# A change to a kernel

A Trainium2 kernel in Tile for eight cores. Each change is traced through the code before it is run; then its result is given, and at the end why.

## The inputs

From the reference program:

~~~python
D_MODEL = 1024
BATCH = 1
SEQ = 1024
DEPTH = 1
D_CONV = D_MODEL
CONV_WIDTH = 3
N_HEADS = 16
HEAD_DIM = 64
D_ATTN = N_HEADS * HEAD_DIM
ATTN_PATTERNS = ((128, 1), (512, 4), (2048, 16))
QB = 128
IN_COLS = 4 * D_CONV + 4 * D_ATTN + 2 * D_MODEL
EPS = 1e-6
kernel_name = "hybrid_gated_shortconv_dilated_alibi_attn"
_drawn_inputs = setup_float32
def setup_float32(seed: int = 0) -> dict:
    key = jax.random.key(0)
    ks = jax.random.split(key, 10)
    f32 = jnp.float32
    x = jax.random.normal(ks[0], (BATCH, SEQ, D_MODEL), f32)
    norm_g = 1.0 + 0.02 * jax.random.normal(ks[1], (DEPTH, D_MODEL), f32)
    w_in = jax.random.normal(ks[2], (DEPTH, D_MODEL, IN_COLS), f32) * D_MODEL ** -0.5
    b_merge = 0.01 * jax.random.normal(ks[3], (DEPTH, 2 * D_MODEL), f32)
    conv_w = jax.random.normal(ks[4], (DEPTH, CONV_WIDTH, D_CONV), f32) * CONV_WIDTH ** -0.5
    w_out_conv = jax.random.normal(ks[5], (DEPTH, D_CONV, D_MODEL), f32) * D_CONV ** -0.5
    w_out_attn = jax.random.normal(ks[6], (DEPTH, D_ATTN, D_MODEL), f32) * D_ATTN ** -0.5
    w_o = jax.random.normal(ks[7], (DEPTH, D_MODEL, D_MODEL), f32) * D_MODEL ** -0.5
    final_g = 1.0 + 0.02 * jax.random.normal(ks[8], (D_MODEL,), f32)
    return {"x": x, "norm_g": norm_g, "w_in": w_in, "b_merge": b_merge,
            "conv_w": conv_w, "w_out_conv": w_out_conv, "w_out_attn": w_out_attn,
            "w_o": w_o, "final_g": final_g}
def setup_float32(seed=0):
    import zlib
    import numpy as np
    out = dict(_drawn_inputs(seed))
    spreads = {}
    factors = {'norm_g': 3.994, 'b_merge': 29.547, 'final_g': 8.952}
    for name, (base, spread) in spreads.items():
        noise = np.random.default_rng([zlib.crc32(name.encode()), seed]).standard_normal(out[name].shape)
        drawn = base * np.exp(spread * noise) if base else spread * noise
        out[name] = __import__('jax').numpy.asarray(drawn.astype(out[name].dtype))
    for name, factor in factors.items():
        out[name] = (out[name] * factor).astype(out[name].dtype)
    return out
def setup_inputs():
    return {k: jnp.asarray(v).astype(jnp.bfloat16) for k, v in setup_float32(0).items()}
~~~

## The kernel

This version passes the check below.

~~~python
import numpy as np
import concourse.bass as bass
from concourse import mybir
from concourse.libnrt import PhysicalAddress
from concourse.replica_groups import get_dma_mask_from_physical
AF = mybir.ActivationFunctionType
ALU = mybir.AluOpType
BF = mybir.dt.bfloat16
F32 = mybir.dt.float32
G8 = [list(range(8))]
EPS = 1e-6
NEG = -1.0e30
ALL = ("core_a", "core_b", "hbm")
def input_shard_spec():
    return {"conv_w": (None, None, ALL), "x": (None, ALL, None)}
def _tables():
    q = np.arange(128)[:, None]
    j = np.arange(1024)[None, :]
    delta = q + 896 - j
    c = np.zeros(delta.shape, np.int64)
    for window, d in ((128, 1), (512, 4), (2048, 16)):
        c += (delta >= 0) & (delta % d == 0) & (delta <= window)
    logc = np.where(c > 0, np.log(np.maximum(c, 1).astype(np.float64)), NEG).astype(np.float32)
    slopes = np.exp2(-8.0 * np.arange(1, 17) / 16).astype(np.float32)
    sl = np.zeros((128, 16), np.float32)
    sl[:, :] = -slopes[None, :]
    return logc, sl, np.eye(128, dtype=np.float32)
def kernel(tc, ins, outs):
    nc = tc.nc
    logc_np, sl_np, eye_np = _tables()
    logc_d = nc.inline_tensor(logc_np)
    sl_d = nc.inline_tensor(sl_np)
    eye_d = nc.inline_tensor(eye_np)
    x, w_in = ins["x"][0], ins["w_in"][0]
    out = outs[0][0]
    with (
        tc.sbuf_pool(name="const", bufs=1) as cp,
        tc.sbuf_pool(name="work", bufs=2) as wp,
        tc.psum_pool(name="pp", bufs=2) as pp,
        tc.psum_pool(name="ps", bufs=1) as ps,
    ):
        uh = [cp.tile([128, 8, 4, 128], BF, name=f"uh{i}") for i in range(2)]
        rb = cp.tile([128, 8, 128], BF, name="rb")
        ra = cp.tile([128, 8, 128], BF, name="ra")
        rg = cp.tile([128, 8, 2, 128], BF, name="rg")
        with tc.collective(
            replica_groups=G8,
            shared_outs=[uh[0][:], uh[1][:], rb[:], ra[:], rg[:]],
            sems=6,
        ) as cc:
            _body(tc, nc, cc, cp, wp, pp, ps, ins, x, w_in, out, eye_d, sl_d, logc_d, uh, rb, ra, rg)
def _body(tc, nc, cc, cp, wp, pp, ps, ins, x, w_in, out, eye_d, sl_d, logc_d, uh, rb, ra, rg):
    xo = cp.tile([128, 1024], BF, name="xo")
    nc.sync.dma_start(out=xo[:], in_=x[:, :])
    ng = cp.tile([128, 1024], BF, name="ng")
    nc.scalar.dma_start(out=ng[:], in_=ins["norm_g"].broadcast_to((128, 1024)))
    eye = cp.tile([128, 128], F32, name="eye")
    nc.scalar.dma_start(out=eye[:], in_=eye_d[:, :])
    pid = nc.sync.partition_id()
    wvz = cp.tile([128, 8, 256], BF, name="wvz")
    wst = {g: cp.tile([128, 8, 128], BF, name=f"w{g}")[:] for g in (0, 1, 2, 3, 4, 5, 8, 9)}
    wst[6] = wvz[:, :, 0:128]
    wst[7] = wvz[:, :, 128:256]
    def load_w(g):
        return nc.sync.dma_start(
            out=wst[g],
            in_=w_in[:, bass.ds(pid * 128 + g * 1024, 128)].rearrange("(k p) c -> p k c", p=128),
        )
    load_w(4)
    load_w(5)
    idn = cp.tile([128, 128], BF, name="idn")
    nc.vector.tensor_copy(idn[:], eye[:])
    warm = cp.tile([128, 512], BF, name="warm")
    nc.gpsimd.memset(warm[:], 0.0)
    mhalf = cp.tile([128, 1], F32, name="mhalf")
    nc.gpsimd.memset(mhalf[:], -0.5)
    wps = pp.tile([128, 512], F32, name="mm")
    for _ in range(14):
        nc.tensor.matmul(wps[:], warm[:, 0:128], warm[:], start=True, stop=True)
    ss = cp.tile([128, 1], F32, name="ss")
    rs = cp.tile([128, 1], F32, name="rs")
    junk = wp.tile([128, 1024], BF, name="junk")
    nc.scalar.activation(junk[:], xo[:], AF.Square, scale=1.0 / 32, accum_out=ss[:])
    xs = cp.tile([128, 1024], BF, name="xs")
    nc.vector.tensor_tensor(xs[:], xo[:], ng[:], ALU.mult)
    nc.vector.tensor_scalar(ss[:], ss[:], EPS, None, ALU.add)
    nc.gpsimd.tensor_tensor(rs[:], ss[:], mhalf[:], ALU.pow)
    nc.vector.tensor_scalar(xs[:], xs[:], rs[:], None, ALU.mult)
    triggers = []
    for hf in range(2):
        tp = ps.tile([128, 4, 128], BF, name=("pt", "o")[hf])
        for k in range(4):
            kk = hf * 4 + k
            nc.tensor.transpose(tp[:, k, :], xs[:, kk * 128 : (kk + 1) * 128], idn[:])
        us = cp.tile([128, 4, 128], BF, name=f"us{hf}")
        (nc.vector.tensor_copy, nc.scalar.copy)[hf](us[:], tp[:])
        inc = cc.remote_dma_broadcast_einops(
            uh[hf][:], us[:], remote_sem=cc.sems[hf], repeat="R p k s -> S p R k s"
        )
        triggers.append(cc.last_trigger)
        cc.wait_inc(cc.sems[hf], inc, acquire=[uh[hf][:]])
    with tc.issue_after(triggers[1].ins):
        nc.gpsimd.memset(wvz[:, 0:1, 0:2], 0.0)
    gate = load_w(6)
    with tc.issue_after(gate.ins):
        load_w(7)
        nsl = cp.tile([128, 2], F32, name="nsl")
        nc.sync.dma_start(out=nsl[:], in_=sl_d[:, bass.ds(pid * 2, 2)])
        logc = cp.tile([128, 1024], F32, name="logc")
        nc.sync.dma_start(out=logc[:], in_=logc_d[:, :])
        cw = cp.tile([128, 3], BF, name="cw")
        nc.sync.dma_start(out=cw[:], in_=ins["conv_w"][0].rearrange("t p -> p t"))
        bm = cp.tile([128, 2], BF, name="bm")
        for t in range(2):
            nc.sync.dma_start(
                out=bm[:, t : t + 1],
                in_=ins["b_merge"][0][bass.ds(pid * 128 + t * 1024, 128)].rearrange("(p o) -> p o", o=1),
            )
        for g in (2, 0, 3, 1, 8, 9):
            load_w(g)
        wo = []
        for n in ("w_out_attn", "w_out_conv", "w_o"):
            t = cp.tile([128, 8, 1024], BF, name=n)
            nc.sync.dma_start(out=t[:], in_=ins[n][0].rearrange("(k p) e -> p k e", p=128))
            wo.append(t)
        woa, woc, wof = wo
        fg = cp.tile([128, 1024], BF, name="fg")
        nc.sync.dma_start(out=fg[:], in_=ins["final_g"][:].unsqueeze(0).broadcast_to((128, 1024)))
    delta = wp.tile([128, 1024], F32, name="lg0")
    nc.gpsimd.iota(delta[:], [[-1, 1024]], base=896, channel_multiplier=1, allow_small_or_imprecise_dtypes=True)
    bias = []
    for h in range(2):
        b = cp.tile([128, 1024], F32, name=f"bias{h}")
        nc.vector.scalar_tensor_tensor(b[:], delta[:], nsl[:, h : h + 1], logc[:], ALU.mult, ALU.add)
        bias.append(b)
    cwf = cp.tile([128, 3], F32, name="cwf")
    nc.vector.tensor_copy(cwf[:], cw[:])
    bmh = cp.tile([128, 2], F32, name="bmh")
    nc.vector.tensor_scalar(bmh[:], bm[:], 0.5, None, ALU.mult)
    def ut(k, r0, r1):
        return uh[k // 4][:, r0:r1, k % 4, :]
    qT = cp.tile([128, 1024], BF, name="qT")
    kT = cp.tile([128, 1024], BF, name="kT")
    pq = ps.tile([128, 1024], F32, name="s0")
    pk = ps.tile([128, 1024], F32, name="s1")
    for k0 in (0, 4):
        for p, g in ((pq, 4), (pk, 5)):
            for hf in range(2):
                for k in range(k0, k0 + 4):
                    nc.tensor.matmul(
                        p[:, hf * 512 : (hf + 1) * 512],
                        wst[g][:, k, :],
                        ut(k, hf * 4, hf * 4 + 4),
                        start=k == 0,
                        stop=k == 7,
                    )
    nc.scalar.activation(qT[:], pq[:], AF.Copy, scale=0.125)
    nc.vector.tensor_copy(kT[:], pk[:])
    vb = cp.tile([128, 8, 128], BF, name="vb")
    sz = cp.tile([128, 8, 128], BF, name="sz")
    for i in range(0, 8, 2):
        p = pp.tile([128, 2, 256], F32, name="mm")
        for j in range(2):
            for k in range(8):
                nc.tensor.matmul(
                    p[:, j, :], uh[k // 4][:, i + j, k % 4, :], wvz[:, k, :], start=k == 0, stop=k == 7
                )
        nc.vector.tensor_copy(vb[:, i : i + 2, :], p[:, :, 0:128])
        th = wp.tile([128, 2, 128], BF, name="th")
        nc.scalar.activation(th[:], p[:, :, 128:256], AF.Tanh, scale=0.5)
        nc.vector.scalar_tensor_tensor(sz[:, i : i + 2, :], th[:], 1.0, p[:, :, 128:256], ALU.add, ALU.mult)
    ogT = cp.tile([128, 8, 128], BF, name="ogT")
    def attn(qb):
        n = (qb + 1) * 128
        qs = slice(qb * 128, n)
        og = wp.tile([128, 128], BF, name="og")
        for h in range(2):
            hs = slice(h * 64, (h + 1) * 64)
            s = ps.tile([128, 1024], F32, name=f"s{h}")
            for c0 in range(0, n, 512):
                c1 = min(c0 + 512, n)
                nc.tensor.matmul(s[:, c0:c1], qT[hs, qs], kT[hs, c0:c1], start=True, stop=True)
            lg = wp.tile([128, 1024], F32, name=f"lg{h}")
            m = wp.tile([128, 1], F32, name=f"m{h}")
            nc.vector.tensor_tensor_reduce(
                lg[:, :n], s[:, :n], bias[h][:, 896 - qb * 128 : 1024], -1.0, 3.0e38, ALU.add, ALU.min, m[:]
            )
            p = wp.tile([128, 1024], BF, name=f"p{h}")
            den = wp.tile([128, 1], F32, name=f"den{h}")
            nc.scalar.activation(p[:, :n], lg[:, :n], AF.Exp, bias=m[:], scale=-1.0, accum_out=den[:])
            rden = wp.tile([128, 1], F32, name=f"rden{h}")
            nc.vector.reciprocal(rden[:], den[:])
            pt = ps.tile([128, 1024], BF, name="pt")
            for kb in range(qb + 1):
                ks = slice(kb * 128, (kb + 1) * 128)
                nc.tensor.transpose(pt[:, ks], p[:, ks], idn[:])
            pts = wp.tile([128, 1024], BF, name=f"pts{h}")
            (nc.vector.tensor_copy, nc.scalar.copy)[h](pts[:, :n], pt[:, :n])
            o = ps.tile([128, 64], F32, name="o")
            for kb in range(qb + 1):
                ks = slice(kb * 128, (kb + 1) * 128)
                nc.tensor.matmul(o[:], pts[:, ks], vb[:, kb, hs], start=kb == 0, stop=kb == qb)
            nc.vector.scalar_tensor_tensor(og[:, hs], o[:], rden[:], sz[:, qb, hs], ALU.mult, ALU.mult)
        ot = ps.tile([128, 128], BF, name="o")
        nc.tensor.transpose(ot[:], og[:], idn[:])
        nc.scalar.activation(ogT[:, qb, :], ot[:], AF.Copy, scale=0.5)
    for qb in range(7, -1, -1):
        attn(qb)
    inc = cc.remote_dma_broadcast_einops(rb[:], ogT[:], remote_sem=cc.sems[2], rearrange="R p S s -> S p R s")
    cc.wait_inc(cc.sems[2], inc, acquire=[rb[:]])
    def proj(g, hf):
        p = pp.tile([128, 512], F32, name="mm")
        for k in range(8):
            nc.tensor.matmul(p[:], wst[g][:, k, :], ut(k, hf * 4, hf * 4 + 4), start=k == 0, stop=k == 7)
        return p
    sa = cp.tile([128, 8, 128], BF, name="sa")
    sg = cp.tile([128, 8, 2, 128], BF, name="sg")
    u = cp.tile([128, 1026], BF, name="u")
    nc.gpsimd.memset(u[:, 0:2], 0.0)
    for hf in range(2):
        sl = slice(hf * 512, (hf + 1) * 512)
        cgs = wp.tile([128, 512], BF, name="cgs")
        nc.scalar.copy(cgs[:], proj(2, hf)[:])
        nc.vector.tensor_tensor(u[:, 2 + hf * 512 : 514 + hf * 512], proj(0, hf)[:], cgs[:], ALU.mult)
        b0 = hf * 512
        cv = wp.tile([128, 512], F32, name="cv")
        nc.gpsimd.tensor_scalar(cv[:], u[:, b0 : b0 + 512], cwf[:, 0:1], None, ALU.mult)
        for t in (1, 2):
            nc.vector.scalar_tensor_tensor(
                cv[:], u[:, b0 + t : b0 + t + 512], cwf[:, t : t + 1], cv[:], ALU.mult, ALU.add
            )
        pz = proj(3, hf)
        th2 = wp.tile([128, 512], F32, name="th2")
        nc.scalar.activation(th2[:], pz[:], AF.Tanh, scale=0.5)
        szc = wp.tile([128, 512], F32, name="szc")
        nc.vector.scalar_tensor_tensor(szc[:], th2[:], 1.0, pz[:], ALU.add, ALU.mult)
        nc.vector.scalar_tensor_tensor(cv[:], szc[:], 0.5, cv[:], ALU.mult, ALU.mult)
        pb = proj(1, hf)
        nc.vector.tensor_tensor(
            sa[:, hf * 4 : hf * 4 + 4, :],
            pb[:].rearrange("p (a b) -> p a b", a=4),
            cv[:].rearrange("p (a b) -> p a b", a=4),
            ALU.mult,
        )
    inc = cc.remote_dma_broadcast_einops(ra[:], sa[:], remote_sem=cc.sems[3], rearrange="R p S s -> S p R s")
    cc.wait_inc(cc.sems[3], inc, acquire=[ra[:]])
    for hf in range(2):
        for t, g in enumerate((8, 9)):
            pg = proj(g, hf)
            th3 = wp.tile([128, 512], BF, name="th3")
            nc.scalar.activation(th3[:], pg[:], AF.Tanh, bias=bmh[:, t : t + 1], scale=0.5)
            nc.vector.tensor_scalar(
                sg[:, hf * 4 : hf * 4 + 4, t, :],
                th3[:].rearrange("p (a b) -> p a b", a=4),
                0.5,
                0.5,
                ALU.mult,
                ALU.add,
            )
    inc = cc.remote_dma_broadcast_einops(
        rg[:].rearrange("p r t s -> p r (t s)"),
        sg[:].rearrange("p r t s -> p r (t s)"),
        remote_sem=cc.sems[4],
        rearrange="R p S s -> S p R s",
    )
    cc.wait_inc(cc.sems[4], inc, acquire=[rg[:]])
    def ymm(w, src, name):
        y = ps.tile([128, 8, 128], F32, name=name)
        for m_ in range(8):
            for k in range(8):
                nc.tensor.matmul(
                    y[:, m_, :], w[:, k, m_ * 128 : (m_ + 1) * 128], src[:, k, :], start=k == 0, stop=k == 7
                )
        return y
    ya = ymm(woa, rb, "s0")
    ga = cp.tile([128, 8, 128], F32, name="ga")
    nc.vector.tensor_tensor(ga[:], ya[:], rg[:, :, 1, :], ALU.mult)
    yc = ymm(woc, ra, "s1")
    gc = cp.tile([128, 8, 128], F32, name="gc")
    mg = cp.tile([128, 8, 128], BF, name="mg")
    for c in range(4):
        cs = slice(c * 2, c * 2 + 2)
        nc.vector.tensor_tensor(gc[:, cs, :], yc[:, cs, :], rg[:, cs, 0, :], ALU.mult)
        nc.vector.tensor_tensor(mg[:, cs, :], ga[:, cs, :], gc[:, cs, :], ALU.add)
    fs = cp.tile([128, 2], F32, name="fs")
    zs = []
    for e in range(2):
        es = slice(e * 512, (e + 1) * 512)
        z = ps.tile([128, 512], F32, name=("pt", "o")[e])
        nc.tensor.matmul(z[:], idn[:], xo[:, es], start=True, stop=False)
        for k in range(8):
            nc.tensor.matmul(z[:], mg[:, k, :], wof[:, k, es], start=False, stop=k == 7)
        junk2 = wp.tile([128, 512], BF, name="junk2")
        nc.scalar.activation(junk2[:], z[:], AF.Square, scale=1.0 / 32, accum_out=fs[:, e : e + 1])
        zs.append(z)
    zg = cp.tile([128, 512], F32, name="zg")
    nc.vector.tensor_tensor(zg[:], zs[0][:], fg[:, 0:512], ALU.mult)
    nc.vector.scalar_tensor_tensor(fs[:, 0:1], fs[:, 0:1], EPS, fs[:, 1:2], ALU.add, ALU.add)
    fr = cp.tile([128, 1], F32, name="fr")
    nc.gpsimd.tensor_tensor(fr[:], fs[:, 0:1], mhalf[:], ALU.pow)
    yo = cp.tile([128, 1024], BF, name="yo")
    nc.scalar.activation(yo[:, 0:512], zg[:], AF.Copy, scale=fr[:])
    nc.vector.scalar_tensor_tensor(yo[:, 512:1024], zs[1][:], fr[:], fg[:, 512:1024], ALU.mult, ALU.mult)
    oa = [t[:].rearrange("p a k s -> p (a k s)").rearrange("p (r e) -> p r e", r=4) for t in uh]
    for arm in tc.SwitchCoreId([mybir.EngineType.Pool], n=128):
        me = arm.logical % 8
        pa = arm.pa
        dst = next(
            c
            for c in (PhysicalAddress.from_phys(pa.phys - pa.phys % 8 + i, pa.node_id) for i in range(8))
            if c.to_logical() % 8 == 0
        )
        mask = 0xFFFF if dst.phys == pa.phys else get_dma_mask_from_physical(pa.phys, dst.phys)
        cc.remote_dma(
            oa[me // 4][:, me % 4, :], yo[:], remote_sem=cc.sems[5], pid=dst.pnc, routing_id=dst.rid, dma_engine_mask=mask
        )
        if me == 0:
            cc.wait_inc(cc.sems[5], 4 * 16 + 4 * 8, acquire=[uh[0][:], uh[1][:]])
    with tc.If(pid == 0):
        for i in range(2):
            nc.sync.dma_start(
                out=out[i * 512 : (i + 1) * 512, :].rearrange("(r p) e -> p r e", p=128), in_=oa[i]
            )
~~~

## The check

Each version is built for the chip and then run in the instruction-level simulator with its race detector on. The run must end, and the outputs must be finite and agree with the reference within bounds. A version can fail by a data race, a semaphore race, a deadlock, NaN or inf, wrong values, a read of memory that it has not written, or a refusal by the build. The simulator fills memory that was never written with NaN and refuses most reads of bytes that still belong to an earlier tile. Tile gives a tile its slot at its first write; tiles of one tag take their slots in the order in which the code first writes them, while other ready work may be reordered; a deadlock over slots is found when the kernel is built.

## Change 1, to the kernel above

~~~diff
--- before.py
+++ after.py
@@ -39,14 +39,14 @@
         tc.psum_pool(name="pp", bufs=2) as pp,
         tc.psum_pool(name="ps", bufs=1) as ps,
     ):
-        uh = [cp.tile([128, 8, 4, 128], BF, name=f"uh{i}") for i in range(2)]
+        uh = [cp.tile([128, 8, 2, 128], BF, name=f"uh{i}") for i in range(4)]
         rb = cp.tile([128, 8, 128], BF, name="rb")
         ra = cp.tile([128, 8, 128], BF, name="ra")
         rg = cp.tile([128, 8, 2, 128], BF, name="rg")
         with tc.collective(
             replica_groups=G8,
-            shared_outs=[uh[0][:], uh[1][:], rb[:], ra[:], rg[:]],
-            sems=6,
+            shared_outs=[*(t[:] for t in uh), rb[:], ra[:], rg[:]],
+            sems=15,
         ) as cc:
             _body(tc, nc, cc, cp, wp, pp, ps, ins, x, w_in, out, eye_d, sl_d, logc_d, uh, rb, ra, rg)
 def _body(tc, nc, cc, cp, wp, pp, ps, ins, x, w_in, out, eye_d, sl_d, logc_d, uh, rb, ra, rg):
@@ -68,6 +68,7 @@
         )
     load_w(4)
     load_w(5)
+    load_w(6)
     idn = cp.tile([128, 128], BF, name="idn")
     nc.vector.tensor_copy(idn[:], eye[:])
     warm = cp.tile([128, 512], BF, name="warm")
@@ -75,7 +76,7 @@
     mhalf = cp.tile([128, 1], F32, name="mhalf")
     nc.gpsimd.memset(mhalf[:], -0.5)
     wps = pp.tile([128, 512], F32, name="mm")
-    for _ in range(14):
+    for _ in range(10):
         nc.tensor.matmul(wps[:], warm[:, 0:128], warm[:], start=True, stop=True)
     ss = cp.tile([128, 1], F32, name="ss")
     rs = cp.tile([128, 1], F32, name="rs")
@@ -83,27 +84,26 @@
     nc.scalar.activation(junk[:], xo[:], AF.Square, scale=1.0 / 32, accum_out=ss[:])
     xs = cp.tile([128, 1024], BF, name="xs")
     nc.vector.tensor_tensor(xs[:], xo[:], ng[:], ALU.mult)
-    nc.vector.tensor_scalar(ss[:], ss[:], EPS, None, ALU.add)
+    nc.gpsimd.tensor_scalar(ss[:], ss[:], EPS, None, ALU.add)
     nc.gpsimd.tensor_tensor(rs[:], ss[:], mhalf[:], ALU.pow)
     nc.vector.tensor_scalar(xs[:], xs[:], rs[:], None, ALU.mult)
     triggers = []
-    for hf in range(2):
-        tp = ps.tile([128, 4, 128], BF, name=("pt", "o")[hf])
-        for k in range(4):
-            kk = hf * 4 + k
+    for j in range(4):
+        tp = ps.tile([128, 2, 128], BF, name=("pt", "o", "s0", "s1")[j])
+        for k in range(2):
+            kk = j * 2 + k
             nc.tensor.transpose(tp[:, k, :], xs[:, kk * 128 : (kk + 1) * 128], idn[:])
-        us = cp.tile([128, 4, 128], BF, name=f"us{hf}")
-        (nc.vector.tensor_copy, nc.scalar.copy)[hf](us[:], tp[:])
+        us = cp.tile([128, 2, 128], BF, name=f"us{j}")
+        (nc.vector.tensor_copy, nc.scalar.copy)[j % 2](us[:], tp[:])
         inc = cc.remote_dma_broadcast_einops(
-            uh[hf][:], us[:], remote_sem=cc.sems[hf], repeat="R p k s -> S p R k s"
+            uh[j][:], us[:], remote_sem=cc.sems[j], repeat="R p k s -> S p R k s"
         )
         triggers.append(cc.last_trigger)
-        cc.wait_inc(cc.sems[hf], inc, acquire=[uh[hf][:]])
-    with tc.issue_after(triggers[1].ins):
-        nc.gpsimd.memset(wvz[:, 0:1, 0:2], 0.0)
-    gate = load_w(6)
+        cc.wait_inc(cc.sems[j], inc, acquire=[uh[j][:]])
+    with tc.issue_after(triggers[-1].ins):
+        nc.gpsimd.memset(wvz[:, 0:1, 128:130], 0.0)
+    gate = load_w(7)
     with tc.issue_after(gate.ins):
-        load_w(7)
         nsl = cp.tile([128, 2], F32, name="nsl")
         nc.sync.dma_start(out=nsl[:], in_=sl_d[:, bass.ds(pid * 2, 2)])
         logc = cp.tile([128, 1024], F32, name="logc")
@@ -138,15 +138,15 @@
     bmh = cp.tile([128, 2], F32, name="bmh")
     nc.vector.tensor_scalar(bmh[:], bm[:], 0.5, None, ALU.mult)
     def ut(k, r0, r1):
-        return uh[k // 4][:, r0:r1, k % 4, :]
+        return uh[k // 2][:, r0:r1, k % 2, :]
     qT = cp.tile([128, 1024], BF, name="qT")
     kT = cp.tile([128, 1024], BF, name="kT")
     pq = ps.tile([128, 1024], F32, name="s0")
     pk = ps.tile([128, 1024], F32, name="s1")
-    for k0 in (0, 4):
+    for k0 in (0, 2, 4, 6):
         for p, g in ((pq, 4), (pk, 5)):
             for hf in range(2):
-                for k in range(k0, k0 + 4):
+                for k in range(k0, k0 + 2):
                     nc.tensor.matmul(
                         p[:, hf * 512 : (hf + 1) * 512],
                         wst[g][:, k, :],
@@ -163,7 +163,7 @@
         for j in range(2):
             for k in range(8):
                 nc.tensor.matmul(
-                    p[:, j, :], uh[k // 4][:, i + j, k % 4, :], wvz[:, k, :], start=k == 0, stop=k == 7
+                    p[:, j, :], uh[k // 2][:, i + j, k % 2, :], wvz[:, k, :], start=k == 0, stop=k == 7
                 )
         nc.vector.tensor_copy(vb[:, i : i + 2, :], p[:, :, 0:128])
         th = wp.tile([128, 2, 128], BF, name="th")
@@ -206,8 +206,8 @@
         nc.scalar.activation(ogT[:, qb, :], ot[:], AF.Copy, scale=0.5)
     for qb in range(7, -1, -1):
         attn(qb)
-    inc = cc.remote_dma_broadcast_einops(rb[:], ogT[:], remote_sem=cc.sems[2], rearrange="R p S s -> S p R s")
-    cc.wait_inc(cc.sems[2], inc, acquire=[rb[:]])
+    inc = cc.remote_dma_broadcast_einops(rb[:], ogT[:], remote_sem=cc.sems[4], rearrange="R p S s -> S p R s")
+    cc.wait_inc(cc.sems[4], inc, acquire=[rb[:]])
     def proj(g, hf):
         p = pp.tile([128, 512], F32, name="mm")
         for k in range(8):
@@ -242,8 +242,8 @@
             cv[:].rearrange("p (a b) -> p a b", a=4),
             ALU.mult,
         )
-    inc = cc.remote_dma_broadcast_einops(ra[:], sa[:], remote_sem=cc.sems[3], rearrange="R p S s -> S p R s")
-    cc.wait_inc(cc.sems[3], inc, acquire=[ra[:]])
+    inc = cc.remote_dma_broadcast_einops(ra[:], sa[:], remote_sem=cc.sems[5], rearrange="R p S s -> S p R s")
+    cc.wait_inc(cc.sems[5], inc, acquire=[ra[:]])
     for hf in range(2):
         for t, g in enumerate((8, 9)):
             pg = proj(g, hf)
@@ -260,10 +260,10 @@
     inc = cc.remote_dma_broadcast_einops(
         rg[:].rearrange("p r t s -> p r (t s)"),
         sg[:].rearrange("p r t s -> p r (t s)"),
-        remote_sem=cc.sems[4],
+        remote_sem=cc.sems[6],
         rearrange="R p S s -> S p R s",
     )
-    cc.wait_inc(cc.sems[4], inc, acquire=[rg[:]])
+    cc.wait_inc(cc.sems[6], inc, acquire=[rg[:]])
     def ymm(w, src, name):
         y = ps.tile([128, 8, 128], F32, name=name)
         for m_ in range(8):
@@ -301,23 +301,27 @@
     yo = cp.tile([128, 1024], BF, name="yo")
     nc.scalar.activation(yo[:, 0:512], zg[:], AF.Copy, scale=fr[:])
     nc.vector.scalar_tensor_tensor(yo[:, 512:1024], zs[1][:], fr[:], fg[:, 512:1024], ALU.mult, ALU.mult)
-    oa = [t[:].rearrange("p a k s -> p (a k s)").rearrange("p (r e) -> p r e", r=4) for t in uh]
+    oa = [t[:].rearrange("p a k s -> p (a k s)").rearrange("p (r e) -> p r e", r=2) for t in uh]
+    def chip_core(pa, rank):
+        cores = (PhysicalAddress.from_phys(pa.phys - pa.phys % 8 + i, pa.node_id) for i in range(8))
+        return next(c for c in cores if c.to_logical() % 8 == rank)
+    def mask_of(src, dst):
+        return 0xFFFF if src.phys == dst.phys else get_dma_mask_from_physical(src.phys, dst.phys)
     for arm in tc.SwitchCoreId([mybir.EngineType.Pool], n=128):
         me = arm.logical % 8
-        pa = arm.pa
-        dst = next(
-            c
-            for c in (PhysicalAddress.from_phys(pa.phys - pa.phys % 8 + i, pa.node_id) for i in range(8))
-            if c.to_logical() % 8 == 0
-        )
-        mask = 0xFFFF if dst.phys == pa.phys else get_dma_mask_from_physical(pa.phys, dst.phys)
+        dst = chip_core(arm.pa, 0)
         cc.remote_dma(
-            oa[me // 4][:, me % 4, :], yo[:], remote_sem=cc.sems[5], pid=dst.pnc, routing_id=dst.rid, dma_engine_mask=mask
+            oa[me // 2][:, me % 2, :],
+            yo[:],
+            remote_sem=cc.sems[7 + me],
+            pid=dst.pnc,
+            routing_id=dst.rid,
+            dma_engine_mask=mask_of(arm.pa, dst),
         )
         if me == 0:
-            cc.wait_inc(cc.sems[5], 4 * 16 + 4 * 8, acquire=[uh[0][:], uh[1][:]])
+            for r in range(8):
+                n = mask_of(chip_core(arm.pa, r), dst).bit_count()
+                cc.wait_inc(cc.sems[7 + r], n, acquire=[oa[r // 2][:, r % 2, :]])
     with tc.If(pid == 0):
-        for i in range(2):
-            nc.sync.dma_start(
-                out=out[i * 512 : (i + 1) * 512, :].rearrange("(r p) e -> p r e", p=128), in_=oa[i]
-            )
+        for r in range(8):
+            nc.sync.dma_start(out=out[r * 128 : (r + 1) * 128, :], in_=oa[r // 2][:, r % 2, :])
~~~

### Trace

1. Hunks in order.
   - `uh` becomes four tiles `[128, 8, 2, 128]`; `sems` goes from 6 to 15.
   - `load_w(6)` moves early, on the sync queue, into `wvz[:, :, 0:128]`.
   - The warm matmul count is 10.
   - The EPS add on `ss` moves to GpSimd.
   - The transpose loop has four trips, over tags `pt`, `o`, `s0`, `s1`, sems 0-3 and tiles `us0`-`us3`.
   - The gate memset is at `wvz[:, 0:1, 128:130]`; the gate load is 7.
   - `ut`, the q/k loop and the v matmul index `uh` by `k // 2`, `k % 2`.
   - The rb, ra and rg broadcasts use sems 4, 5 and 6.
   - The gather to core 0 uses one semaphore per sender, 7 to 14, with eight waits and eight output DMAs.

2. Space and semaphore count. The old `uh` took 2 × 8·4·128·2 = 16384 bytes per partition; the new takes 4 × 8·2·128·2 = 16384. `us` was 2 × 1024 bytes and is now 4 × 512. Semaphore indices run 0-3, 4, 5, 6, then `7 + me` with me at most 7, so 14 is the highest of 15. No index is shared by two uses.

3. Early `load_w(6)`. Does anything later overwrite its bytes? The memset moved to columns 128:130, which belong to `wst[7] = wvz[:, :, 128:256]`. The load for g=6 writes columns 0:128 of every k. The memset's two columns are overwritten by `gate = load_w(7)`, a write after a write that Tile orders. Columns 0:128 and 128:256 are therefore both filled with weights before `wvz[:, k, :]` is read.

4. Could the gate form a cycle? `load_w(7)` waits for the memset, which is issued behind `triggers[-1]` on GpSimd. The last trigger needs `us3`, which needs the transposes, `xs`, `idn` and `rs`. Those need `xo`, `ng` and `eye`, all queued earlier than the gate: `xo` is first on sync, `ng` and `eye` are on scalar. Nothing upstream needs a load behind the gate. If a wait for sems[0] sits between two triggers on a queue, every core has already issued its trigger 0 by then, so the waits resolve in the order 0, 1, 2, 3. No cycle appears.

5. `nc.gpsimd.tensor_scalar(ss[:], ss[:], EPS, None, ALU.add)`: the operand is `[128, 1]` fp32 in SBUF, written by the ScalarE accumulator. GpSimd may read SBUF, and the kernel already uses this instruction for `cv`. The next Pool instruction, the `pow`, reads `ss` on the same partitions, so each Q7 core reads what it wrote itself; Tile also sees the read-after-write. `rs` then feeds VectorE through a Tile semaphore. Legal and ordered.

6. PSUM slots. `s0` and `s1` are sized by `[128, 1024]` fp32, two banks each; `pt`, `o` and two `mm` slots take one each: 8 banks in all, unchanged. First trip, j=0: `tp` in `pt`, transposes kk = 0, 1, VectorE copy. Trip j=2: `tp` in `s0`, kk = 4, 5, VectorE. Last trip, j=3: `s1`, kk = 6, 7, ScalarE. `pq` and `pk` are the next tiles of `s0` and `s1` and are first written after those copies release the slots. Does `pq` need its slot before `tp` frees it? Its own inputs need `uh[0]`, and `us2`'s copy does not depend on `pq`, so there is no slot cycle. The VectorE and ScalarE copies read different banks.

7. Transposes write bf16 to PSUM in unit-step rows of 128 elements, starting at 0 and 256 bytes. The PSUM page of the Trainium skill says 2-byte transposes write pairs as 4-byte words, correct where runs are even and aligned. Both conditions hold, and nothing accumulates there.

8. Broadcast data. `us{j}[:, k, :]` holds feature block 2j+k for the core's 128 rows. It lands in `uh[j][:, R, k, :]`. `ut(k, ...)` reads `uh[k // 2][:, r0:r1, k % 2, :]`: k=0 gives uh[0] slot 0, k=3 gives uh[1] slot 1, k=7 gives uh[3] slot 1. The v matmul uses the same mapping. Each read follows `cc.wait_inc(cc.sems[j], inc, acquire=[uh[j][:]])`.

9. The q/k loop. k0 takes 0, 2, 4, 6 with two k each, so k covers 0..7 once per bank. Four groups are open at once: `pq` halves and `pk` halves, 2048 bytes each and therefore in four distinct banks. `start=k == 0` is the first matmul in each, so no zero region clears another group's bits.

10. The final layout. `oa[j]` flattens 8·2·128 = 2048 elements into r=2, e=1024. Rank 0 goes to oa[0] row 0, rank 3 to oa[1] row 1, rank 7 to oa[3] row 1. The output reads `oa[r // 2][:, r % 2, :]` into rows r·128..r·128+127. The old form sent rank 4i+r to rows i·512 + r·128, so the result is the same. Shapes are `[128, 1024]` on both sides.

11. Are the counts right? The sender uses `mask_of(arm.pa, dst)`, and the receiver recomputes `mask_of(chip_core(arm.pa, r), dst)`. `chip_core` walks the eight physical cores of the same chip and picks logical rank r, the same formula as for `dst`. For r=0 source equals destination, giving 0xFFFF and 16. The old total 4·16 + 4·8 = 96 fits four senders at 16 and four at 8, which is what a popcount per mask gives if the masks have 16 bits within one half and 8 across. The body of `get_dma_mask_from_physical` is not printed. Each semaphore now has one sender and is awaited at that sender's full count, so no other sender's increment can meet the wait; the DMA page of the Trainium skill advises one semaphore per in-flight transfer.

12. May a remote write reach core 0's `uh` while core 0 still reads it? A sender's `yo` needs its `mg`, hence `rg` from core 0. Core 0 sends `rg` only after `sg` is complete, after `proj(8)` and `proj(9)`. Its `rb` and `ra` sends, also needed, follow the q/k, v and other `proj` reads through data. Every `uh` tile's last reader on core 0 is thus upstream of any sender's `yo`. Splitting `uh` does not alter that chain.

13. Do the narrower acquires cover the output reads? The eight slices `oa[r // 2][:, r % 2, :]` tile all four buffers, and each output DMA reads exactly one acquired slice. The waits sit in the me == 0 arm on Pool; the output DMAs follow on sync under `tc.If(pid == 0)`, ordered by Tile through the acquired bytes. Whether `acquire` takes a sliced view is decided in builder code that is not printed; the printed remote write already takes such a slice as its destination.

14. Weighing: indices, counts, slots and banks all close. The riskiest new access is the output DMA reading `oa[r // 2][:, r % 2, :]` after a wait on only its own semaphore; `cc.wait_inc(cc.sems[7 + r], n, acquire=[oa[r // 2][:, r % 2, :]])` closes it. What doubt remains lies in the unseen mask helper and the sliced acquire. A pass is the forecast.

Verdict before the run: it passes the check (chance of passing: 84 in 100).

### Result

The version passed the check.

## Why change 1 passed

A near version was refused by the build:

~~~text
AssertionError: tensor_scalar on nc.gpsimd: op0=add and op1=pow must each be one of bypass, add, subtract, mult, max, min, is_equal, is_gt, is_ge, is_le, is_lt, the Pool engine's TENSOR_SCALAR op set (neuron-cc: NCC_IXCG966 "Instruction engine check failed (Pool)"; a bit-vector op pair is a Vector-engine-only form there, NCC_IBIR766). not_equal and the bit-vector ops run on nc.vector.tensor_scalar; divide, pow, mod and abs_max on neither engine's tensor_scalar
~~~

From that version to this one:

~~~diff
--- before.py
+++ after.py
@@ -85,5 +85,6 @@
     xs = cp.tile([128, 1024], BF, name="xs")
     nc.vector.tensor_tensor(xs[:], xo[:], ng[:], ALU.mult)
-    nc.gpsimd.tensor_scalar(rs[:], ss[:], EPS, -0.5, ALU.add, ALU.pow)
+    nc.gpsimd.tensor_scalar(ss[:], ss[:], EPS, None, ALU.add)
+    nc.gpsimd.tensor_tensor(rs[:], ss[:], mhalf[:], ALU.pow)
     nc.vector.tensor_scalar(xs[:], xs[:], rs[:], None, ALU.mult)
     triggers = []
~~~

The place closest to breaking is the EPS step that this change moves to GpSimd. The near version fused it with the power in one instruction: `nc.gpsimd.tensor_scalar(rs[:], ss[:], EPS, -0.5, ALU.add, ALU.pow)`. The build refused that: its message says each of `op0` and `op1` must be in the Pool engine's TENSOR_SCALAR set, names `op1=pow`, and adds that pow runs on neither engine's `tensor_scalar`. This rule comes from the message.

The passing version splits the work. `nc.gpsimd.tensor_scalar(ss[:], ss[:], EPS, None, ALU.add)` uses only add, which the message lists. `nc.gpsimd.tensor_tensor(rs[:], ss[:], mhalf[:], ALU.pow)` takes the power as a `tensor_tensor`, outside that rule, with -0.5 read from `mhalf`, which was filled earlier by a memset. `ss`, `mhalf` and `rs` are all `[128, 1]` from partition 0, so in the power each Q7 core reads only what it wrote itself.

The gather holds for a separate reason: each sender has its own semaphore, and every output DMA reads exactly one slice named in `acquire=[oa[r // 2][:, r % 2, :]]`, so that read itself carries the wait.

The trace in hindsight. Step 5 decided it, though it argued legality from `cv`, whose operation is mult; the message shows that add is also in the Pool set.

Step 13 is false in "The waits sit in the me == 0 arm on Pool": `cc.wait_inc` there executes nothing on any engine. The later output DMAs carry the waits, because they read the acquired slices. For the same reason the case in step 4 of a wait that sits between two triggers on a queue does not arise; its finding of no cycle stands.

Recounted: 16384 bytes for `uh` before and after, 8 PSUM banks, 15 semaphores and the old total 96 all agree.

Steps 11 and 13 rested on lines not printed: the mask helper and the sliced `acquire`. The pass settles both for the build and simulator only; chip behaviour is not run.

To carry over. When a scalar step moves to GpSimd or two steps are fused into one `tensor_scalar`, check each ALU operation against that instruction's Pool set, not merely that the instruction already appears there with another operation.
